# A change to a kernel

A Trainium2 kernel in raw Bass for eight cores. Each change is traced through the code before it is run; then its result is given, and at the end why.

## The inputs

From the reference program:

~~~python
D_MODEL = 2048
BATCH = 4
SEQ = 2048
DEPTH = 2
DEC_BATCH = 128
DEC_SEQ = 8
PAST_LEN = 16384
PAGE_SIZE = 128
D_POOL = D_MODEL // 4
D_SCONV = 3 * D_MODEL // 8
D_CCONV = D_MODEL - D_POOL - D_SCONV
POOL_WINDOWS = (2, 4, 8, 16)
N_POOL_GROUPS = len(POOL_WINDOWS)
POOL_GROUP = D_POOL // N_POOL_GROUPS
POOL_BUF = max(POOL_WINDOWS) - 1
SCONV_K = 3
CCONV_K = 31
FFN_CONV_K = 3
D_FF = 5632
D_IN = D_POOL + 3 * D_SCONV + 2 * D_CCONV
EPS = 1e-6
kernel_name = "hybrid_pool_shortconv_conformer_decoder_step"
def setup_inputs(seed: int = 0) -> dict:
    key = jax.random.key(seed)
    ks = jax.random.split(key, 24)
    f32 = jnp.float32
    nrm = lambda k, shape, s: jax.random.normal(k, shape, f32) * s
    return {
        "x_prompt": nrm(ks[0], (BATCH, SEQ, D_MODEL), 1.0),
        "x_sample": nrm(ks[1], (DEC_BATCH, DEC_SEQ, D_MODEL), 1.0),
        "state_pool": nrm(ks[2], (DEPTH, DEC_BATCH, POOL_BUF, D_POOL), 1.0),
        "state_sconv": nrm(ks[3], (DEPTH, DEC_BATCH, SCONV_K - 1, D_SCONV), 1.0),
        "state_cconv": nrm(ks[4], (DEPTH, DEC_BATCH, CCONV_K - 1, D_CCONV), 0.5),
        "state_ffn": nrm(ks[5], (DEPTH, DEC_BATCH, FFN_CONV_K - 1, 2 * D_FF), 1.0),
        "norm1_g": 1.0 + nrm(ks[6], (DEPTH, D_MODEL), 0.02),
        "w_in": nrm(ks[7], (DEPTH, D_MODEL, D_IN), D_MODEL ** -0.5),
        "pool_w": nrm(ks[8], (DEPTH, N_POOL_GROUPS, POOL_GROUP, POOL_GROUP), POOL_GROUP ** -0.5),
        "pool_scale": 1.0 + nrm(ks[9], (DEPTH, D_POOL), 0.02),
        "sconv_w": nrm(ks[10], (DEPTH, SCONV_K, D_SCONV), SCONV_K ** -0.5),
        "cconv_w": nrm(ks[11], (DEPTH, CCONV_K, D_CCONV), CCONV_K ** -0.5),
        "cconv_b": nrm(ks[12], (DEPTH, D_CCONV), 0.02),
        "cconv_norm_g": 1.0 + nrm(ks[13], (DEPTH, D_CCONV), 0.02),
        "w_out": nrm(ks[14], (DEPTH, D_MODEL, D_MODEL), D_MODEL ** -0.5),
        "norm2_g": 1.0 + nrm(ks[15], (DEPTH, D_MODEL), 0.02),
        "w_up": nrm(ks[16], (DEPTH, D_MODEL, 2 * D_FF), D_MODEL ** -0.5),
        "ffn_conv_w": nrm(ks[17], (DEPTH, FFN_CONV_K, 2 * D_FF), FFN_CONV_K ** -0.5),
        "w_down": nrm(ks[18], (DEPTH, D_FF, D_MODEL), D_FF ** -0.5),
        "final_norm_g": 1.0 + nrm(ks[19], (D_MODEL,), 0.02),
    }
~~~

## The kernel

This version passes the check below. Parts that the changes do not touch are left out, as marked.

~~~python
from contextlib import ExitStack
import numpy as np
import concourse.bass as bass
import concourse.mybir as mybir
from concourse.bass_utils import run_bass_kernel_spmd
F32 = mybir.dt.float32
BF16 = mybir.dt.bfloat16
AF = mybir.ActivationFunctionType
ALU = mybir.AluOpType
D = 2048
DEPTH = 2
SEQ = 2048
D_POOL, D_SC, D_CC = 512, 768, 768
# ... lines 14 to 23 stand in the diff
NF = 44
ENGS = ("pe", "act", "dve", "pool", "sp")
class Op:
    __slots__ = ("eng", "fn", "deps", "idx", "milestone", "mnum", "is_dma",
                 "dma_sem", "dma_val", "pre_dma_wait")
    def __init__(self, eng, fn):
        self.eng = eng
        self.fn = fn
        self.deps = []
        self.idx = -1
        self.milestone = False
        self.mnum = 0
        self.is_dma = False
        self.dma_sem = None
        self.dma_val = 0
        self.pre_dma_wait = None
class Sched:
    def __init__(self, n_dma_sems=12):
        self.ops = {e: [] for e in ENGS}
        self.res_w = {}
        self.res_r = {}
        self.n_dma_sems = n_dma_sems
        self.dma_count = {e: 0 for e in ENGS}
    def op(self, eng, fn, reads=(), writes=(), dma=False):
# ... lines 48 to 50 left out
        def add(d):
            if d is None:
                return
            if d.is_dma:
                dmadeps[id(d)] = d
            else:
                b = best.get(d.eng)
                if b is None or d.idx > b.idx:
                    best[d.eng] = d
# ... lines 60 to 86 left out
    def emit(self, block_fns, sems, dma_sems):
        plans = {}
        for e in ENGS:
# ... lines 90 to 92 left out
            for o in self.ops[e]:
                waits = []
                if o.pre_dma_wait is not None:
                    s, v = o.pre_dma_wait
                    if known_dma.get(s, 0) < v:
                        known_dma[s] = v
                        waits.append(("dma", s, v))
                for d in o.deps:
                    if d.is_dma:
                        if known_dma.get(d.dma_sem, 0) < d.dma_val:
                            known_dma[d.dma_sem] = d.dma_val
                            waits.append(("dma", d.dma_sem, d.dma_val))
                    else:
# ... lines 106 to 111 left out
                        waits.append(("eng", d))
                plan.append(waits)
# ... lines 114 to 144 left out
def _vec_layout():
    off = {}
    n = 0
    def add(name, c):
        nonlocal n
        off[name] = n
        n += c
# ... lines 152 to 191 left out
def build_program():
    nc = bass.Bass("TRN2", target_bir_lowering=False)
    def din(name, shape):
# ... lines 195 to 201 stand in the diff
    stc_d = din("st_cconv", [DEPTH, 480, D_CC])
    stf_d = din("st_ffn", [DEPTH, 32, 2 * D_FF])
    vecs_d = din("vecs", [128, NV])
# ... lines 205 to 216 stand in the diff
    o_cconv_p = dout("o_cconv_p", [DEPTH, 30, D_CC])
    o_ffn_p = dout("o_ffn_p", [DEPTH, 2, 2 * D_FF])
    o_pool_s = dout("o_pool_s", [DEPTH, 240, D_POOL])
    o_sconv_s = dout("o_sconv_s", [DEPTH, 32, D_SC])
    o_cconv_s = dout("o_cconv_s", [DEPTH, 480, D_CC])
    o_ffn_s = dout("o_ffn_s", [DEPTH, 32, 2 * D_FF])
    S = Sched()
# ... lines 224 to 250 stand in the diff
    class Buf:
        def __init__(self, lo, n):
            self.lo = lo
            self.ap = ar[:, lo:lo + n]
            self.res = seg(lo, lo + n)
# ... lines 256 to 262 stand in the diff
    tailb = [Buf(OX + 512 + 128 * k, 128) for k in range(2)]
    stX = [Buf(OX + 256 * k, 256) for k in range(2)]
    oTX = Buf(OX + 512, 256)
    oPX = Buf(OX + 768, 256)
    pA = es.enter_context(nc.psum_tensor("pA", [128, 1536], F32))
# ... lines 268 to 275 left out
    block = es.enter_context(nc.Block())
    def V(name, c=0, n=1):
# ... lines 278 to 288 stand in the diff
    def wlres(k):
        return [("h", 2 * k), ("h", 2 * k + 1)]
    def ccres(i):
        return [("m", 2 * i), ("m", 2 * i + 1)]
# ... lines 293 to 297 left out
    midq = []
# ... lines 299 to 315 left out
        res = [("w", h) for h in hs]
# ... lines 317 to 322 left out
    def flush_deferred():
        pend = deferred[:]
# ... lines 325 to 331 stand in the diff
        other = "pB" if psn == "pA" else "pA"
        mids = midq[:]
        midq.clear()
# ... lines 335 to 341 stand in the diff
                    reads=wres + rhs_res(k), writes=[psn])
            for step, fn in mids:
                if j == step:
                    fn(other)
# ... lines 346 to 354 stand in the diff
        if op1 is None:
            S.op("dve", lambda e: e.tensor_scalar(out=out, in0=in0, scalar1=s1, scalar2=None, op0=op0),
                 reads=reads, writes=writes)
        else:
            S.op("dve", lambda e: e.tensor_scalar(out=out, in0=in0, scalar1=s1, scalar2=s2, op0=op0, op1=op1),
                 reads=reads, writes=writes)
    def dve_stt(out, in0, s, in1, reads, writes, op0=ALU.mult, op1=ALU.add):
        S.op("dve", lambda e: e.scalar_tensor_tensor(out=out, in0=in0, scalar=s, in1=in1, op0=op0, op1=op1),
             reads=reads, writes=writes)
    def act(out, in_, func, reads, writes, bias=None, scale=None):
        if bias is not None and scale is not None:
            S.op("act", lambda e: e.activation(out=out, in_=in_, func=func, bias=bias, scale=scale), reads=reads, writes=writes)
        elif bias is not None:
            S.op("act", lambda e: e.activation(out=out, in_=in_, func=func, bias=bias), reads=reads, writes=writes)
        elif scale is not None:
            S.op("act", lambda e: e.activation(out=out, in_=in_, func=func, scale=scale), reads=reads, writes=writes)
        else:
            S.op("act", lambda e: e.activation(out=out, in_=in_, func=func), reads=reads, writes=writes)
# ... lines 373 to 379 stand in the diff
            self.late = None
        def add(self, src, src_res):
# ... lines 382 to 396 stand in the diff
        def drain(self):
            if self.late is not None:
                self.late()
# ... lines 400 to 418 stand in the diff
        tl = [(stg_rot["i"] + j) % 4 for j in range(len(rows))]
        stg_rot["i"] += len(rows)
        for ti, (r0, n) in zip(tl, rows):
# ... lines 422 to 434 left out
        for ti, (r0, n) in zip(tl, rows):
# ... lines 436 to 443 left out
    def store_tail(src_ap, ncols, src_res, dst_ap):
        def go():
            ck = next_c()
            cres = ("pC", ck)
            S.op("pe", lambda e: e.transpose(out=pC[0:ncols, ck * 512: ck * 512 + 128], in_=src_ap, identity=identF[:]),
                 reads=list(src_res) + ["identF"], writes=[cres])
            b = tailb[tstate["i"] % 2]
            tstate["i"] += 1
            act(b.ap[0:ncols, :], pC[0:ncols, ck * 512: ck * 512 + 128], AF.Copy, [cres], b.res)
# ... lines 453 to 467 stand in the diff
    for b in E:
        zero(b.ap, b.res)
    S.op("dve", lambda e: e.memset(onesF.ap, 1.0), writes=onesF.res)
    S.op("dve", lambda e: e.memset(ssq.ap, 1.0), writes=ssq.res)
    def x_load(ti):
        src, r0, n, col0 = tiles[ti]
        xi, xr = xin[ti % NXI], xin_res[ti % NXI]
        S.op("sp", lambda e: e.dma_start(out=xi[0:n, :], in_=src[r0:r0 + n, :]), writes=xr, dma=True)
    def x_turn(ti):
        src, r0, n, col0 = tiles[ti]
# ... lines 478 to 480 left out
        for half in range(2):
            psn = next_ps()
            ps = PS[psn]
            for j in range(8):
                kc = half * 8 + j
                S.op("pe", lambda e, ps=ps, j=j, kc=kc: e.transpose(
# ... lines 487 to 501 stand in the diff
        act(ssq.ap[:, 0:nt], ssq.ap[:, 0:nt], AF.Sqrt, ssq.res + ["epsT"], ssq.res, bias=epsT[:], scale=1.0 / D)
        S.op("dve", lambda e: e.reciprocal(out=ssq.ap[:, 0:nt], in_=ssq.ap[:, 0:nt]), reads=ssq.res, writes=ssq.res)
        ps = PS[psn]
        for ti, (src, r0, n, col0) in enumerate(tiles):
            dg = tb[1].ap[:, col0:col0 + n]
            dve_ts(dg[0:n, :], identF[0:n, 0:n], ssq.ap[0:n, ti:ti + 1], ssq.res + ["identF"], [("dg", ti)] + (tb[1].res if ti == 0 else []))
# ... lines 508 to 514 stand in the diff
        x_load(ti)
    S.op("sp", lambda e: e.dma_start(out=vecs[:, 16:NV], in_=vecs_d[:, 16:NV]), writes=["vecs"], dma=True)
    S.op("sp", lambda e: e.dma_start(out=cnt[:], in_=cnt_d.rearrange("p (a b) -> p a b", a=4)), writes=["cnt"], dma=True)
    for ti in range(len(tiles)):
        x_turn(ti)
        if ti + NXI < len(tiles):
# ... lines 521 to 529 stand in the diff
        for (d0, dn, e0, sh, er, dr) in parts:
            for i in range(3):
                src = eb.ap[:, e0 + i * sh: e0 + i * sh + dn]
                w = V((wname, l, i), ci)
                d = db.ap[:, d0:d0 + dn]
                if i == 0 and first == "act":
                    continue
                elif i == 0:
                    dve_ts(d, src, w, er + ["vecs"], dr)
                elif hold:
                    held_ops.append(lambda d=d, src=src, w=w, er=er, dr=dr: dve_stt(d, src, w, d, er + ["vecs"] + dr, dr))
                else:
                    dve_stt(d, src, w, d, er + ["vecs"] + dr, dr)
    def mul_r(out, ps_ap, lo, hi, psn, res):
        dve_tt(out, ps_ap, R0[:, lo:hi], ALU.mult, [psn, "R0"], res)
    pre_stats = []
    kslot = {4: 12, 5: 13, 3: 14, 6: 15, 2: 1, 7: 3, 1: 5, 8: 7, 0: 9, 9: 11}
    for i in range(6):
        kslot[10 + i] = 2 * i
# ... lines 549 to 565 stand in the diff
                   vecs[:, o:o + 32].unsqueeze(2).to_broadcast([128, 32, 32]), ALU.mult, ["vecs", "mskB"], slres(2 * i))
        def cconv_spread(i, Eb):
# ... lines 568 to 589 stand in the diff
                w = V(("cw", l, t), i)
                if t == 0:
                    dve_ts(dst, src, w, Eb.part(VS, VS + 608) + ["vecs"], dres, s2=V(("cb", l), i), op1=ALU.add)
# ... lines 593 to 602 stand in the diff
        for i in range(6):
            Eb = E[i % 2]
            Ebf = Eb.ap.bitcast(BF16)
            sg = tb[0]
            if i == 0:
# ... lines 608 to 636 stand in the diff
                taps_matrix(i)
            store_tail(Eb.ap[:, VT_P:VT_P + 30], 30, Eb.part(VT_P, VT_P + 30), o_cconv_p[l, :, i * 128:(i + 1) * 128])
            store_tail(Eb.ap[:, VS + 480:VS + 608], 128, Eb.part(VS, VS + 608), o_cconv_s[l, 22 * 16:30 * 16, i * 128:(i + 1) * 128])
# ... lines 640 to 692 stand in the diff
            sh = 1
# ... lines 694 to 700 stand in the diff
                sh *= 2
                step += 1
# ... lines 703 to 725 stand in the diff
        sconv(3, after_c=[lambda: cc_norm_out(2)], after_h=[lambda: cc_norm_out(3)])
        pool_group(1)
        sconv(4, after_c=[lambda: cc_norm_out(4)], after_h=[lambda: cc_norm_out(5)])
# ... lines 729 to 744 stand in the diff
            v = st.ap.rearrange("p (a b) -> p a b", b=32)
            for side in range(2):
                c0 = side * D_FF + sg * 512
                src = stf_d[l, :, c0:c0 + 512].rearrange("r (ch q c) -> q r ch c", q=4, c=32)
# ... lines 749 to 752 left out
        def ffn_up(f, l=l):
            sg, fi = f // 4, f % 4
            st = stX[sg % 2]
            stv = st.ap.rearrange("p (a b) -> p a b", b=32)
            oT3 = oTX.ap.rearrange("p (a b) -> p a b", b=32)
            oP3 = oPX.ap.rearrange("p (a b) -> p a b", b=32)
            if fi == 0 and (sg + 1) * 4 < NF:
                ffn_state_load(sg + 1)
            for side in range(2):
                uc = side * NF + f
                ch = side * 4 + fi
                Eb = E[ectr["i"] % 3]
# ... lines 765 to 800 stand in the diff
                    dss = o_ffn_s[l, :, c0:c0 + 512].rearrange("r (ch q c) -> q r ch c", q=4, c=32)
                    dsp = o_ffn_p[l, :, c0:c0 + 512].rearrange("r (ch q c) -> q r ch c", q=4, c=32)
# ... lines 803 to 809 left out
        def last_weights(k):
            r0 = (LASTF[0] + k) * 128
            S.op("pool", lambda e: e.dma_start(out=wl(k), in_=w_down_d[DEPTH - 1, r0:r0 + 128, :]), writes=wlres(k), dma=True)
# ... lines 813 to 831 stand in the diff
        nxt = ("n1g", l + 1) if l + 1 < DEPTH else None
# ... lines 833 to 845 left out
    f0, nf = LASTF
# ... lines 847 to 857 stand in the diff
        sa, sb_, sr = R0[:, 4 * ti:4 * ti + 1], R0[:, 4 * ti + 1:4 * ti + 2], R0[:, 4 * ti + 2:4 * ti + 3]
        def bank(b, lo, hi, ps=ps, ck=ck):
            return ps[:, b * 512 + lo:b * 512 + hi] if b < 3 else pC[:, ck * 512 + lo:ck * 512 + hi]
# ... lines 861 to 867 stand in the diff
            m = (f0 + k) % 16
# ... lines 869 to 896 left out
def kernel(**inp):
    inp = {k: np.asarray(v) for k, v in inp.items()}
# ... lines 899 to 901 left out
    vecs = _pack_vecs(inp)
    ident = np.eye(128, dtype=np.float32)
    fng_rows = np.ascontiguousarray(np.broadcast_to(inp["final_norm_g"].astype(np.float32), (128, D)))
# ... lines 905 to 918 stand in the diff
            "st_cconv": np.stack([_jmajor(inp["state_cconv"][l, sl]) for l in range(DEPTH)]),
            "st_ffn": np.stack([_jmajor(inp["state_ffn"][l, sl]) for l in range(DEPTH)]),
            "vecs": vecs,
# ... lines 922 to 927 stand in the diff
            "w_up": inp["w_up"],
            "w_down": inp["w_down"],
        }
        in_maps.append(m)
    res = run_bass_kernel_spmd(nc, in_maps, core_ids=list(range(NCORES)))
    R = res.results
    B = 4
    y_prompt = np.zeros((B, SEQ, D), np.float32)
# ... lines 936 to 944 left out
    for c in range(NCORES):
        b, half = c // 2, c % 2
# ... lines 947 to 955 stand in the diff
                new_cconv_p[l, b] = r["o_cconv_p"][l]
# ... lines 957 to 965 left out
~~~

## The check

Each version is built for the chip and then run in the instruction-level simulator with its race detector on. The run must end, and the outputs must be finite and agree with the reference within bounds. A version can fail by a data race, a semaphore race, a deadlock, NaN or inf, wrong values, a read of memory that it has not written, or a refusal by the build. The simulator fills memory that was never written with NaN and refuses most reads of bytes that still belong to an earlier tile.

## Change 1, to the kernel above

~~~diff
--- before.py
+++ after.py
@@ -14,10 +14,14 @@
 D_FF = 5632
 D_IN = 4352
 EPS = 1e-6
-NP = 1056
+NIN = [1072, 1040]
+NOUT = [1042, 1040]
+XOFF = [0, 2]
+NX = NIN[0]
+NY = NOUT[1]
 NS = 128
-T = NP + NS
-BLKS = [(0, 512), (512, 512), (1024, 160)]
+TH = NIN[0] + NS
+W = NOUT[0] + NS
 NCORES = 8
 WSLOTS = 5
 FGS = [[(0, 11), (11, 11), (22, 11), (33, 5), (38, 6)], [(0, 11), (11, 11), (22, 11), (33, 7), (40, 4)]]
@@ -195,7 +199,7 @@
         return nc.dram_tensor(name, list(shape), F32, kind="ExternalInput").ap()
     def dout(name, shape):
         return nc.dram_tensor(name, list(shape), F32, kind="ExternalOutput").ap()
-    xp_d = din("xp", [NP, D])
+    xp_d = din("xp", [NX, D])
     xs_d = din("xs", [NS, D])
     stp_d = din("st_pool", [DEPTH, 240, D_POOL])
     sts_d = din("st_sconv", [DEPTH, 32, D_SC])
@@ -205,12 +209,13 @@
     cnt_d = din("cnt", [128, 4 * 16])
     fng_d = din("fng_rows", [128, D])
     ident_d = din("ident", [128, 128])
+    live_d = din("live", [128, 1])
     w_in_d = din("w_in", [DEPTH, D, D_IN])
     pool_w_d = din("pool_w", [DEPTH, 4, 128, 128])
     w_out_d = din("w_out", [DEPTH, D, D])
     w_up_d = din("w_up", [DEPTH, D, 2 * D_FF])
     w_down_d = din("w_down", [DEPTH, D_FF, D])
-    yp_d = dout("yp", [NP, D])
+    yp_d = dout("yp", [NY, D])
     ys_d = dout("ys", [NS, D])
     o_pool_p = dout("o_pool_p", [DEPTH, 15, D_POOL])
     o_sconv_p = dout("o_sconv_p", [DEPTH, 2, D_SC])
@@ -224,27 +229,28 @@
     es = ExitStack()
     def sb(name, shape, dt):
         return es.enter_context(nc.sbuf_tensor("sb_" + name, shape, dt))
-    xT = sb("xT", [128, 16, T], F32)
-    hT = sb("hT", [128, 16, T], BF16)
-    mixR = sb("mix", [128, 16 * T], BF16)
+    xT = sb("xT", [128, 16, W], F32)
+    hT = sb("hT", [128, 16, TH], BF16)
+    mixR = sb("mix", [128, 16 * W], BF16)
     mixF = mixR[:].bitcast(F32)
     NHALF = 2 * WSLOTS
     wr = sb("wr", [128, NHALF * 8, 128], BF16)
     vecs = sb("vecs", [128, NV], F32)
-    R0 = sb("R0", [128, T], F32)
+    R0 = sb("R0", [128, TH], F32)
     identF = sb("identF", [128, 128], F32)
     onesB = sb("onesB", [128, 128], BF16)
     epsT = sb("epsT", [128, 1], F32)
+    live = sb("live", [128, 1], F32)
     mskB = sb("mskB", [128, 32], BF16)
     cnt = sb("cnt", [128, 4, 16], F32)
     poolw = sb("poolw", [128, 4, 128], BF16)
-    EW = 1218
-    OX = 3 * EW + 2 * T
+    EW = 1204
+    OX = 3 * EW + 2 * TH
     AW = OX + 1024
-    PW = 1439
+    PW = 1425
     ar = sb("ar", [128, AW], F32)
-    FS = 2 + NP
-    CUTS = sorted(set([FS, EW + FS, 2 * EW + FS, 3 * EW + NP, 3 * EW + T + NP, 0, EW, 2 * EW, 3 * EW, 3 * EW + T, OX, AW, PW, 2 * PW, 3 * PW, 3 * PW + 16]
+    CUTS = sorted(set([k * EW + 2 + n for k in range(3) for n in NOUT] + [3 * EW + k * TH + n for k in range(2) for n in NOUT]
+                      + [0, EW, 2 * EW, 3 * EW, 3 * EW + TH, OX, AW, PW, 2 * PW, 3 * PW, 3 * PW + 16]
                       + [OX + 128 * i for i in range(8)] + [D, D + 1024]))
     def seg(lo, hi):
         return [("ar", a) for a, b in zip(CUTS, CUTS[1:]) if a < hi and b > lo]
@@ -256,7 +262,7 @@
         def part(self, a, b):
             return seg(self.lo + a, self.lo + b)
     E = [Buf(k * EW, EW) for k in range(3)]
-    tb = [Buf(3 * EW + k * T, T) for k in range(2)]
+    tb = [Buf(3 * EW + k * TH, TH) for k in range(2)]
     PE_ = [Buf(k * PW, PW) for k in range(3)]
     f16b = Buf(3 * PW, 16)
     stg = [Buf(OX + 128 * k, 128) for k in range(4)]
@@ -278,11 +284,11 @@
         o = VOFF[name] + c
         return vecs[:, o:o + n]
     def slot(m):
-        return mixR[:, m * T:(m + 1) * T]
+        return mixR[:, m * W:(m + 1) * W]
     def slres(m):
         return [("m", m)] if m < 12 else [("m", m, t) for t in range(4)]
     def ccf(i):
-        return mixF[:, i * T:(i + 1) * T]
+        return mixF[:, i * W:(i + 1) * W]
     LASTF = FGS[-1][-1]
     def wl(k):
         return hT[:, 2 * k:2 * k + 2, :].rearrange("p a b -> p (a b)")[:, 0:D]
@@ -325,7 +331,9 @@
         deferred.clear()
         for f in pend:
             f()
-    def chunk(src_ap, nk, order, rhs_fn, rhs_res):
+    def blks(n):
+        return [(c, min(512, n - c)) for c in range(0, n, 512)]
+    def chunk(src_ap, nk, order, rhs_fn, rhs_res, width):
         base, wres = wload(src_ap, nk)
         psn = next_ps()
         ps = PS[psn]
@@ -335,7 +343,7 @@
         pend = deferred[:]
         deferred.clear()
         for j, k in enumerate(order):
-            for (c0, n) in BLKS:
+            for (c0, n) in blks(width):
                 S.op("pe", lambda e, j=j, k=k, c0=c0, n=n: e.matmul(
                     ps[:, c0:c0 + n], lhsT=wr[:, base + k, :], rhs=rhs_fn(k)[:, c0:c0 + n],
                     start=(j == 0), stop=(j == nk - 1)),
@@ -346,9 +354,9 @@
         for f in pend:
             f()
         return psn
-    def proj(wd, l, col0):
+    def proj(wd, l, col0, width):
         return chunk(wcols(wd, l, 0, 16, col0), 16, range(16),
-                     lambda k: hT[:, k, :], lambda k: [("h", k)])
+                     lambda k: hT[:, k, :], lambda k: [("h", k)], width)
     def dve_tt(out, in0, in1, op, reads, writes):
         S.op("dve", lambda e: e.tensor_tensor(out=out, in0=in0, in1=in1, op=op), reads=reads, writes=writes)
     def dve_ts(out, in0, s1, reads, writes, s2=None, op0=ALU.mult, op1=None):
@@ -373,7 +381,8 @@
     def zero(ap, res):
         S.op("dve", lambda e: e.memset(ap, 0.0), writes=res)
     class SumSq:
-        def __init__(self, n, acc, sqs, fin, fin_res):
+        def __init__(self, n, acc, sqs, fin, fin_res, width):
+            self.width = width
             self.n, self.acc, self.sqs = n, acc, sqs
             self.fin, self.fin_res = fin, fin_res
             self.i = 0
@@ -382,15 +391,15 @@
             i = self.i
             self.i += 1
             if i == 0:
-                act(self.acc.ap[:, 0:T], src, AF.Square, src_res, self.acc.res)
+                act(self.acc.ap[:, 0:self.width], src, AF.Square, src_res, self.acc.res)
                 return
             q = self.sqs[i % len(self.sqs)]
             if len(self.sqs) == 1:
                 self.drain()
-            act(q.ap[:, 0:T], src, AF.Square, src_res, q.res)
+            act(q.ap[:, 0:self.width], src, AF.Square, src_res, q.res)
             last = i == self.n - 1
             self.drain()
-            self.late = lambda: dve_tt(self.fin if last else self.acc.ap[:, 0:T], self.acc.ap[:, 0:T], q.ap[:, 0:T], ALU.add,
+            self.late = lambda: dve_tt(self.fin if last else self.acc.ap[:, 0:self.width], self.acc.ap[:, 0:self.width], q.ap[:, 0:self.width], ALU.add,
                                        self.acc.res + q.res, self.fin_res if last else self.acc.res)
             if last:
                 self.drain()
@@ -400,19 +409,19 @@
                 self.late = None
         def finish(self, psn, out, out_res, inv_n):
             ps = PS[psn]
-            for (c0, n) in BLKS:
+            for (c0, n) in blks(self.width):
                 S.op("pe", lambda e, c0=c0, n=n: e.matmul(ps[:, c0:c0 + n], lhsT=onesB[:], rhs=self.fin[:, c0:c0 + n],
                                                           start=True, stop=True),
                      reads=self.fin_res + ["onesB"], writes=[psn])
-            act(out, ps[:, 0:T], AF.Ln, [psn, "epsT"], out_res, bias=epsT[:], scale=inv_n)
+            act(out, ps[:, 0:self.width], AF.Ln, [psn, "epsT"], out_res, bias=epsT[:], scale=inv_n)
             act(out, out, AF.Exp, out_res, out_res, scale=-0.5)
-    def norm_sum():
-        return SumSq(16, tb[1], [E[0], E[1]], E[2].ap.bitcast(BF16)[:, 0:T], E[2].res)
-    def h_part(gname, c):
-        act(hT[:, c, :], xT[:, c, :], AF.Copy, [("x", c), "vecs"], [("h", c)], scale=V(gname, c))
-    def add_x(psn, dc):
+    def norm_sum(width):
+        return SumSq(16, tb[1], [E[0], E[1]], E[2].ap.bitcast(BF16)[:, 0:width], E[2].res, width)
+    def h_part(gname, c, x0, width):
+        act(hT[:, c, 0:width], xT[:, c, x0:x0 + width], AF.Copy, [("x", c), "vecs"], [("h", c)], scale=V(gname, c))
+    def add_x(psn, dc, x0, width):
         ps = PS[psn]
-        dve_tt(xT[:, dc, :], ps[:, 0:T], xT[:, dc, :], ALU.add, [psn, ("x", dc)], [("x", dc)])
+        dve_tt(xT[:, dc, x0:x0 + width], ps[:, 0:width], xT[:, dc, x0:x0 + width], ALU.add, [psn, ("x", dc)], [("x", dc)])
     held = []
     def state_load(src, nrows):
         rows = [(r, min(120, nrows - r)) for r in range(0, nrows, 120)]
@@ -453,15 +462,17 @@
             S.op("act", lambda e: e.dma_start(out=dst_ap, in_=b.ap[0:ncols, :]), reads=b.res, dma=True)
         deferred.append(go)
     S.op("sp", lambda e: e.dma_start(out=identF[:], in_=ident_d), writes=["identF"], dma=True)
+    S.op("act", lambda e: e.dma_start(out=live[:], in_=live_d), writes=["live"], dma=True)
     S.op("dve", lambda e: e.memset(onesB[:], 1.0), writes=["onesB"])
     S.op("dve", lambda e: e.memset(epsT[:], EPS), writes=["epsT"])
     dve_tt(E[0].ap[:, 0:32], identF[:, 0:32], identF[:, 32:64], ALU.add, ["identF"], E[0].res)
     dve_tt(E[0].ap[:, 32:64], identF[:, 64:96], identF[:, 96:128], ALU.add, ["identF"] + E[0].res, E[0].res)
     dve_tt(mskB[:], E[0].ap[:, 0:32], E[0].ap[:, 32:64], ALU.add, E[0].res, ["mskB"])
     NXI = 4
-    xin = [mixF[:, 4 * k * (T // 2):4 * k * (T // 2) + D] for k in range(NXI)]
+    xin = [mixF[:, 4 * k * (W // 2):4 * k * (W // 2) + D] for k in range(NXI)]
     xin_res = [[r for j in range(4) for r in slres(4 * k + j)] for k in range(NXI)]
-    tiles = [(xp_d, i * 128, 128, i * 128) for i in range(8)] + [(xp_d, 1024, 32, 1024), (xs_d, 0, 128, NP)]
+    tiles = [(xp_d, i * 128, 128, i * 128) for i in range(8)] + [(xp_d, 1024, NX - 1024, 1024), (xs_d, 0, 128, NX)]
+    XCUT = NX - NOUT[0]
     onesF = Buf(OX + 768, 128)
     ssq = Buf(OX + 896, 16)
     xjunk = E[2].ap.bitcast(BF16)[:, 0:D]
@@ -487,15 +498,22 @@
                     out=ps[:, j * 128: j * 128 + n], in_=xi[0:n, kc * 128:(kc + 1) * 128], identity=identF[0:n, 0:n]),
                     reads=xr + ["identF"], writes=[psn])
             src_v = ps[:, 0:1024].rearrange("p (a b) -> p a b", a=8)[:, :, 0:n]
-            dst_v = xT[:, half * 8:(half + 1) * 8, col0:col0 + n]
+            cut = max(XCUT - col0, 0)
+            dst_v = xT[:, half * 8:(half + 1) * 8, col0 + cut - XCUT:col0 + n - XCUT]
+            if cut:
+                gv = V(("n1g", 0), half * 8, 8).unsqueeze(2).to_broadcast([128, 8, cut])
+                dve_tt(hT[:, half * 8:(half + 1) * 8, col0:col0 + cut], src_v[:, :, 0:cut], gv, ALU.mult, [psn, "gain"],
+                       [("h", c) for c in range(half * 8, half * 8 + 8)])
+                src_v = src_v[:, :, cut:n]
             if half == 0:
                 act(dst_v, src_v, AF.Copy, [psn], [("xt", ti, half)])
             else:
                 S.op("dve", lambda e, dst_v=dst_v, src_v=src_v: e.tensor_copy(out=dst_v, in_=src_v), reads=[psn], writes=[("xt", ti, half)])
         for half in (1, 0):
-            xv = xT[:, half * 8:(half + 1) * 8, col0:col0 + n]
-            gv = V(("n1g", 0), half * 8, 8).unsqueeze(2).to_broadcast([128, 8, n])
-            dve_tt(hT[:, half * 8:(half + 1) * 8, col0:col0 + n], xv, gv, ALU.mult, [("xt", ti, half), "gain"],
+            cut = max(XCUT - col0, 0)
+            xv = xT[:, half * 8:(half + 1) * 8, col0 + cut - XCUT:col0 + n - XCUT]
+            gv = V(("n1g", 0), half * 8, 8).unsqueeze(2).to_broadcast([128, 8, n - cut])
+            dve_tt(hT[:, half * 8:(half + 1) * 8, col0 + cut:col0 + n], xv, gv, ALU.mult, [("xt", ti, half), "gain"],
                    [("h", c) for c in range(half * 8, half * 8 + 8)])
     def x_rms(psn):
         nt = len(tiles)
@@ -508,7 +526,7 @@
             S.op("pe", lambda e, dg=dg, n=n, col0=col0: e.matmul(
                 ps[:, col0:col0 + n], lhsT=onesF.ap[0:n, :], rhs=dg[0:n, :], start=True, stop=True),
                 reads=[("dg", ti)] + onesF.res, writes=[psn])
-        act(R0[:], ps[:, 0:T], AF.Copy, [psn] + tb[1].res, ["R0"])
+        act(R0[:], ps[:, 0:TH], AF.Copy, [psn] + tb[1].res, ["R0"])
     x_load(0)
     S.op("sp", lambda e: e.dma_start(out=vecs[:, 0:16], in_=vecs_d[:, 0:16]), writes=["gain"], dma=True)
     for ti in range(1, NXI):
@@ -521,9 +539,10 @@
             x_load(ti + NXI)
     midq.append((9, x_rms))
     held_ops = []
-    def conv3(db, eb, s_off, wname, l, ci, first, hold=False):
-        parts = ((0, NP, 0, 1, eb.part(0, s_off), db.part(0, NP)),
-                 (NP, NS, s_off, 16, eb.part(s_off, s_off + 160), db.part(NP, T)))
+    def conv3(db, eb, np_, wname, l, ci, first, hold=False):
+        s_off = 2 + np_
+        parts = ((0, np_, 0, 1, eb.part(0, s_off), db.part(0, np_)),
+                 (np_, NS, s_off, 16, eb.part(s_off, s_off + 160), db.part(np_, np_ + NS)))
         if first == "act":
             for (d0, dn, e0, sh, er, dr) in parts:
                 act(db.ap[:, d0:d0 + dn], eb.ap[:, e0:e0 + dn], AF.Copy, er + ["vecs"], dr, scale=V((wname, l, 0), ci))
@@ -549,17 +568,20 @@
     ahead.extend(mixer_states(0))
     state_load(*ahead.pop(0))
     for l in range(DEPTH):
+        NI, NO, x0 = NIN[l], NOUT[l], XOFF[l]
+        TI, TO, cut = NI + NS, NO + NS, NI - NO
         S.op("pool", lambda e, l=l: e.dma_start(out=poolw[:], in_=pool_w_d[l].rearrange("g c d -> c g d")),
              writes=["poolw"], dma=True)
         def mid_stats():
             if pre_stats:
                 st = pre_stats.pop()
-                midq.append((7, lambda psn: st.finish(psn, R0[:], ["R0"], 1.0 / D)))
+                midq.append((7, lambda psn: st.finish(psn, R0[:, 0:st.width], ["R0"], 1.0 / D)))
         o4 = D_POOL + 3 * D_SC
         VT_P, VS = 544, 576
-        csum = SumSq(6, tb[1], [E[2]], slot(15), slres(15))
-        XL = NP + 28
+        csum = SumSq(6, tb[1], [E[2]], slot(15)[:, 0:TO], slres(15), TO)
+        XL = NO + 28
         XS = [slot(12 + j)[:, 0:XL] for j in range(4)]
+        pad = 30 - cut
         def taps_matrix(i, l=l):
             o = VOFF[("cwp", l)] + 32 * i
             dve_tt(slot(2 * i)[:, 0:1024].rearrange("p (a b) -> p a b", b=32), mskB[:].unsqueeze(1).to_broadcast([128, 32, 32]),
@@ -568,22 +590,22 @@
             Ebf = Eb.ap.bitcast(BF16)
             for j in range(4):
                 for t in range(4):
-                    S.op("sp", lambda e, j=j, t=t: e.dma_start(
+                    S.op("sp", lambda e, j=j, t=t, XS=XS, XL=XL: e.dma_start(
                         out=XS[j][32 * t:32 * t + 32, :], in_=Ebf[32 * j:32 * j + 32, t:t + XL]),
                         reads=Eb.part(0, VT_P), writes=[("m", 12 + j, t)], dma=True)
         def cconv_pe(psn, i, l=l):
             ps = PS[psn]
             wt = slot(2 * i)[:, 0:1024].rearrange("p (a b) -> p a b", b=32)
-            for (c0, n) in ((0, 512), (512, 512), (1024, NP - 1024)):
+            for (c0, n) in blks(NO):
                 for q in range(8):
                     for j in range(4):
-                        S.op("pe", lambda e, c0=c0, n=n, q=q, j=j: e.matmul(
+                        S.op("pe", lambda e, c0=c0, n=n, q=q, j=j, XS=XS: e.matmul(
                             ps[32 * j:32 * j + 32, c0:c0 + n], lhsT=wt[:, 8 * j + q, :],
                             rhs=XS[j][:, 4 * q + c0:4 * q + c0 + n], start=(q == 0), stop=(q == 7)),
                             reads=slres(2 * i) + slres(12 + j), writes=[psn])
-            act(ccf(i)[:, 0:NP], ps[:, 0:NP], AF.Identity, [psn, "vecs"], ccres(i), bias=V(("cb", l), i))
+            act(ccf(i)[:, 0:NO], ps[:, 0:NO], AF.Identity, [psn, "vecs"], ccres(i), bias=V(("cb", l), i))
         def cconv_sample(i, Eb, t0, t1, l=l):
-            dst = ccf(i)[:, NP:T]
+            dst = ccf(i)[:, NO:TO]
             dres = [("ccs", i)] + (slres(2 * i + 1) if t0 == 0 else [])
             for t in range(t0, t1):
                 src = Eb.ap[:, VS + t * 16: VS + t * 16 + NS]
@@ -593,10 +615,10 @@
                 else:
                     dve_stt(dst, src, w, dst, Eb.part(VS, VS + 608) + ["vecs"] + dres, dres)
         def cconv_sq(i, csum=csum):
-            csum.add(ccf(i), ccres(i) + [("ccs", i)])
+            csum.add(ccf(i)[:, 0:TO], ccres(i) + [("ccs", i)])
         for b in E[:2]:
             zero(b.ap[:, 0:16], b.res)
-            zero(b.ap[:, 543:544], b.res)
+            zero(b.ap[:, (30 + NO) // 2:(30 + NO) // 2 + 1], b.res)
         if l > 0:
             for k in range(6):
                 taps_matrix(k)
@@ -608,29 +630,30 @@
                 mid_stats()
             elif i > 1:
                 midq.append((8, lambda psn, i=i: cconv_pe(psn, i - 2)))
-            psn = proj(w_in_d, l, o4 + D_CC + i * 128)
+            psn = proj(w_in_d, l, o4 + D_CC + i * 128, TI)
             ps = PS[psn]
             if i > 1:
                 cconv_spread(i - 1, E[(i - 1) % 2])
             pc, cres = load_state_T()
             act(Eb.ap[:, VS:VS + 480], pc, AF.Copy, cres, Eb.part(VS, VS + 608))
+            sga = sg.ap[:, 0:TI]
             if i == 0 and l > 0:
-                act(sg.ap, ps[:, 0:T], AF.Copy, [psn], sg.res)
-                dve_tt(sg.ap, sg.ap, R0[:], ALU.mult, sg.res + ["R0"], sg.res)
+                act(sga, ps[:, 0:TI], AF.Copy, [psn], sg.res)
+                dve_tt(sga, sga, R0[:, 0:TI], ALU.mult, sg.res + ["R0"], sg.res)
             else:
-                mul_r(sg.ap, ps[:, 0:T], 0, T, psn, sg.res)
-            act(sg.ap, sg.ap, AF.Sigmoid, sg.res, sg.res)
-            dve_tt(sg.ap, sg.ap, R0[:], ALU.mult, sg.res + ["R0"], sg.res)
+                mul_r(sga, ps[:, 0:TI], 0, TI, psn, sg.res)
+            act(sga, sga, AF.Sigmoid, sg.res, sg.res)
+            dve_tt(sga, sga, R0[:, 0:TI], ALU.mult, sg.res + ["R0"], sg.res)
             if i > 0:
                 cconv_sample(i - 1, E[(i - 1) % 2], 22, 31)
             if i > 1:
                 cconv_sq(i - 2)
-            psn = proj(w_in_d, l, o4 + i * 128)
+            psn = proj(w_in_d, l, o4 + i * 128, TI)
             ps = PS[psn]
             vres = Eb.part(0, VT_P)
-            dve_tt(Ebf[:, 30:30 + NP], ps[:, 0:NP], sg.ap[:, 0:NP], ALU.mult, [psn] + sg.res, vres)
-            dve_tt(Eb.ap[:, VS + 480:VS + 608], ps[:, NP:T], sg.ap[:, NP:T], ALU.mult, [psn] + sg.res, Eb.part(VS, VS + 608))
-            dve_tt(Eb.ap[:, VT_P:VT_P + 30], ps[:, NP - 30:NP], sg.ap[:, NP - 30:NP], ALU.mult, [psn] + sg.res, Eb.part(VT_P, VT_P + 30))
+            dve_tt(Ebf[:, pad:pad + NI], ps[:, 0:NI], sg.ap[:, 0:NI], ALU.mult, [psn] + sg.res, vres)
+            dve_tt(Eb.ap[:, VS + 480:VS + 608], ps[:, NI:TI], sg.ap[:, NI:TI], ALU.mult, [psn] + sg.res, Eb.part(VS, VS + 608))
+            dve_tt(Eb.ap[:, VT_P:VT_P + 30], ps[:, NI - 30:NI], sg.ap[:, NI - 30:NI], ALU.mult, [psn] + sg.res, Eb.part(VT_P, VT_P + 30))
             if i == 0:
                 cconv_spread(0, Eb)
             if l == 0:
@@ -640,53 +663,58 @@
             cconv_sample(i, Eb, 0, 22)
         def cc_norm_out(i, l=l):
             yt = E[2]
-            dve_stt(yt.ap[:, 0:T], ccf(i), V(("cg", l), i), tb[1].ap, ccres(i) + [("ccs", i)] + tb[1].res + ["vecs"], yt.res,
+            dve_stt(yt.ap[:, 0:TO], ccf(i)[:, 0:TO], V(("cg", l), i), tb[1].ap[:, 0:TO], ccres(i) + [("ccs", i)] + tb[1].res + ["vecs"], yt.res,
                     op1=ALU.mult)
-            act(slot(2 * i), yt.ap[:, 0:T], AF.Silu, yt.res, ccres(i))
+            act(slot(2 * i)[:, 0:TO], yt.ap[:, 0:TO], AF.Silu, yt.res, ccres(i))
         o1 = D_POOL
-        SS_OFF = 2 + NP
+        SS_OFF = 2 + NO
         def sconv(i, after_c=(), after_h=(), l=l):
             Eb = E[i % 2]
             g = tb[0]
             if i == 0:
                 midq.append((8, lambda psn: cconv_pe(psn, 4)))
-            psn = proj(w_in_d, l, o1 + D_SC + i * 128)
+            psn = proj(w_in_d, l, o1 + D_SC + i * 128, TI)
             if i == 0:
                 cconv_spread(5, E[1])
-            zero(Eb.ap[:, 0:2], Eb.part(0, SS_OFF))
+            if cut == 0:
+                zero(Eb.ap[:, 0:2], Eb.part(0, SS_OFF))
             ps = PS[psn]
             pc, cres = load_state_T()
             sres = Eb.part(SS_OFF, SS_OFF + 160)
             act(Eb.ap[:, SS_OFF:SS_OFF + 32], pc, AF.Copy, cres, sres)
-            mul_r(g.ap, ps[:, 0:T], 0, T, psn, g.res)
-            dve_tt(g.ap, g.ap, R0[:], ALU.mult, g.res + ["R0"], g.res)
+            ga = g.ap[:, 0:TI]
+            mul_r(ga, ps[:, 0:TI], 0, TI, psn, g.res)
+            dve_tt(ga, ga, R0[:, 0:TI], ALU.mult, g.res + ["R0"], g.res)
             for f in after_c:
                 f()
-            psn = proj(w_in_d, l, o1 + 2 * D_SC + i * 128)
+            psn = proj(w_in_d, l, o1 + 2 * D_SC + i * 128, TI)
             ps = PS[psn]
-            dve_tt(Eb.ap[:, 2:2 + NP], ps[:, 0:NP], g.ap[:, 0:NP], ALU.mult, [psn] + g.res, Eb.part(0, SS_OFF))
-            dve_tt(Eb.ap[:, SS_OFF + 32:SS_OFF + 160], ps[:, NP:T], g.ap[:, NP:T], ALU.mult, [psn] + g.res, sres)
-            store_tail(Eb.ap[:, NP:NP + 2], 2, Eb.part(0, SS_OFF), o_sconv_p[l, :, i * 128:(i + 1) * 128])
+            a0 = max(cut - 2, 0)
+            dve_tt(Eb.ap[:, 2 + NO - (NI - a0):2 + NO], ps[:, a0:NI], g.ap[:, a0:NI], ALU.mult, [psn] + g.res, Eb.part(0, SS_OFF))
+            dve_tt(Eb.ap[:, SS_OFF + 32:SS_OFF + 160], ps[:, NI:TI], g.ap[:, NI:TI], ALU.mult, [psn] + g.res, sres)
+            store_tail(Eb.ap[:, NO:NO + 2], 2, Eb.part(0, SS_OFF), o_sconv_p[l, :, i * 128:(i + 1) * 128])
             store_tail(Eb.ap[:, SS_OFF + 128:SS_OFF + 160], 32, sres, o_sconv_s[l, :, i * 128:(i + 1) * 128])
-            conv3(g, Eb, SS_OFF, "sw", l, i, "dve")
-            dve_tt(g.ap, g.ap, R0[:], ALU.mult, g.res + ["R0"], g.res)
+            conv3(g, Eb, NO, "sw", l, i, "dve")
+            dve_tt(g.ap[:, 0:TO], g.ap[:, 0:TO], R0[:, cut:TI], ALU.mult, g.res + ["R0"], g.res)
             for f in after_h:
                 f()
-            psn = proj(w_in_d, l, o1 + i * 128)
+            psn = proj(w_in_d, l, o1 + i * 128, TI)
             ps = PS[psn]
-            dve_tt(slot(kslot[4 + i]), ps[:, 0:T], g.ap, ALU.mult, [psn] + g.res, slres(kslot[4 + i]))
-        P_OFF, PS_OFF = 15, 15 + NP
+            dve_tt(slot(kslot[4 + i])[:, 0:TO], ps[:, cut:TI], g.ap[:, 0:TO], ALU.mult, [psn] + g.res, slres(kslot[4 + i]))
+        P_OFF, PS_OFF = 15, 15 + NO
         def pool_group(g, l=l):
             kwin = (2, 4, 8, 16)[g]
             E0, E1, E2 = PE_
-            psn = proj(w_in_d, l, g * 128)
-            zero(E0.ap[:, 0:P_OFF], E0.res)
+            psn = proj(w_in_d, l, g * 128, TI)
+            a0 = max(cut - P_OFF, 0)
+            if cut == 0:
+                zero(E0.ap[:, 0:P_OFF], E0.res)
             ps = PS[psn]
             pc, cres = load_state_T()
             act(E0.ap[:, PS_OFF:PS_OFF + 240], pc, AF.Copy, cres, E0.res)
-            mul_r(E0.ap[:, P_OFF:P_OFF + NP], ps[:, 0:NP], 0, NP, psn, E0.res)
-            mul_r(E0.ap[:, PS_OFF + 240:PS_OFF + 368], ps[:, NP:T], NP, T, psn, E0.res)
-            store_tail(E0.ap[:, P_OFF + NP - 15:P_OFF + NP], 15, E0.res, o_pool_p[l, :, g * 128:(g + 1) * 128])
+            mul_r(E0.ap[:, P_OFF + NO - (NI - a0):P_OFF + NO], ps[:, a0:NI], a0, NI, psn, E0.res)
+            mul_r(E0.ap[:, PS_OFF + 240:PS_OFF + 368], ps[:, NI:TI], NI, TI, psn, E0.res)
+            store_tail(E0.ap[:, P_OFF + NO - 15:P_OFF + NO], 15, E0.res, o_pool_p[l, :, g * 128:(g + 1) * 128])
             store_tail(E0.ap[:, PS_OFF + 240:PS_OFF + 368], 128, E0.res, o_pool_s[l, 7 * 16:15 * 16, g * 128:(g + 1) * 128])
             cur = E0
             others = [E1, E2]
@@ -694,7 +722,7 @@
             step = 0
             while sh < kwin:
                 nxt = others[step % 2]
-                dve_tt(nxt.ap[:, sh:P_OFF + NP], cur.ap[:, sh:P_OFF + NP], cur.ap[:, 0:P_OFF + NP - sh], ALU.add, cur.res, nxt.res)
+                dve_tt(nxt.ap[:, sh:P_OFF + NO], cur.ap[:, sh:P_OFF + NO], cur.ap[:, 0:P_OFF + NO - sh], ALU.add, cur.res, nxt.res)
                 dve_tt(nxt.ap[:, PS_OFF + sh * 16:PS_OFF + 368], cur.ap[:, PS_OFF + sh * 16:PS_OFF + 368],
                        cur.ap[:, PS_OFF:PS_OFF + 368 - sh * 16], ALU.add, cur.res, nxt.res)
                 cur = nxt
@@ -703,23 +731,24 @@
             d = slot(kslot[g])
             dr = slres(kslot[g])
             inv = 1.0 / kwin
-            dve_stt(d[:, 0:NP], cur.ap[:, P_OFF:P_OFF + NP], inv, E0.ap[:, P_OFF:P_OFF + NP], cur.res + E0.res, dr, op1=ALU.subtract)
-            dve_stt(d[:, NP:T], cur.ap[:, PS_OFF + 240:PS_OFF + 368], inv, E0.ap[:, PS_OFF + 240:PS_OFF + 368],
+            dve_stt(d[:, 0:NO], cur.ap[:, P_OFF:P_OFF + NO], inv, E0.ap[:, P_OFF:P_OFF + NO], cur.res + E0.res, dr, op1=ALU.subtract)
+            dve_stt(d[:, NO:TO], cur.ap[:, PS_OFF + 240:PS_OFF + 368], inv, E0.ap[:, PS_OFF + 240:PS_OFF + 368],
                     cur.res + E0.res, dr, op1=ALU.subtract)
-            dve_tt(f16b.ap, cur.ap[:, P_OFF:P_OFF + 16], cnt[:, g, :], ALU.mult, cur.res + ["cnt"], f16b.res)
-            dve_tt(d[:, 0:16], f16b.ap, E0.ap[:, P_OFF:P_OFF + 16], ALU.subtract, f16b.res + E0.res + dr, dr)
+            c0 = 2 - x0
+            dve_tt(f16b.ap, cur.ap[:, P_OFF + c0:P_OFF + c0 + 16], cnt[:, g, :], ALU.mult, cur.res + ["cnt"], f16b.res)
+            dve_tt(d[:, c0:c0 + 16], f16b.ap, E0.ap[:, P_OFF + c0:P_OFF + c0 + 16], ALU.subtract, f16b.res + E0.res + dr, dr)
             def pool_mm(psn2):
                 ps2 = PS[psn2]
-                for (c0, n) in BLKS:
+                for (c0, n) in blks(TO):
                     S.op("pe", lambda e, c0=c0, n=n: e.matmul(ps2[:, c0:c0 + n], lhsT=poolw[:, g, :], rhs=d[:, c0:c0 + n],
                                                               start=True, stop=True),
                          reads=["poolw"] + dr, writes=[psn2])
-                act(d, ps2[:, 0:T], AF.Copy, [psn2, "vecs"], dr, scale=V(("psc", l), g))
+                act(d[:, 0:TO], ps2[:, 0:TO], AF.Copy, [psn2, "vecs"], dr, scale=V(("psc", l), g))
             deferred.append(lambda: midq.append((7, pool_mm)))
         sconv(0, after_c=[lambda: cconv_sample(5, E[1], 22, 31), lambda: cconv_sq(4)],
               after_h=[lambda: midq.append((8, lambda psn: cconv_pe(psn, 5)))])
         sconv(1, after_c=[lambda: cconv_sq(5)],
-              after_h=[lambda: midq.append((8, lambda psn: csum.finish(psn, tb[1].ap, tb[1].res, 1.0 / D_CC)))])
+              after_h=[lambda: midq.append((8, lambda psn: csum.finish(psn, tb[1].ap[:, 0:TO], tb[1].res, 1.0 / D_CC)))])
         pool_group(3)
         sconv(2, after_c=[lambda: cc_norm_out(0)], after_h=[lambda: cc_norm_out(1)])
         pool_group(2)
@@ -729,16 +758,18 @@
         pool_group(0)
         sconv(5)
         order = [10 + i for i in range(6)] + [0, 1, 2, 3] + [4 + i for i in range(6)]
-        nsum = norm_sum()
+        nsum = norm_sum(TO)
         for dc in range(16):
             psn = chunk(wcols(w_out_d, l, 0, 16, dc * 128), 16, order,
-                        lambda k: slot(kslot[k]), lambda k: slres(kslot[k]))
-            add_x(psn, dc)
-            nsum.add(xT[:, dc, :], [("x", dc)])
-            h_part(("n2g", l), dc)
+                        lambda k: slot(kslot[k]), lambda k: slres(kslot[k]), TO)
+            add_x(psn, dc, x0, TO)
+            if l == 0:
+                dve_ts(xT[:, dc, 0:2], xT[:, dc, 0:2], live[:], [("x", dc), "live"], [("x", dc)])
+            nsum.add(xT[:, dc, x0:x0 + TO], [("x", dc)])
+            h_part(("n2g", l), dc, x0, TO)
         pre_stats.append(nsum)
         FG = FGS[l]
-        FS_OFF = 2 + NP
+        FS_OFF = 2 + NO
         ectr = {"i": 0}
         def ffn_state_load(sg):
             st = stX[sg % 2]
@@ -765,36 +796,36 @@
                 ectr["i"] += 1
                 first = f == 0 and side == 0
                 pres, sres = Eb.part(0, FS_OFF), Eb.part(FS_OFF, FS_OFF + 160)
-                S.op("dve", lambda e, Eb=Eb, ch=ch: e.transpose(out=Eb.ap[:, FS_OFF:FS_OFF + 32], in_=stv[:, ch, :]),
+                S.op("dve", lambda e, Eb=Eb, ch=ch, FS_OFF=FS_OFF: e.transpose(out=Eb.ap[:, FS_OFF:FS_OFF + 32], in_=stv[:, ch, :]),
                      reads=st.res, writes=sres)
                 if ectr["i"] <= 3:
                     zero(Eb.ap[:, 0:2], pres)
                 if first:
                     mid_stats()
-                psn = proj(w_up_d, l, side * D_FF + f * 128)
+                psn = proj(w_up_d, l, side * D_FF + f * 128, TO)
                 ps = PS[psn]
-                ev, es_ = Eb.ap[:, 2:2 + NP], Eb.ap[:, FS_OFF + 32:FS_OFF + 160]
+                ev, es_ = Eb.ap[:, 2:2 + NO], Eb.ap[:, FS_OFF + 32:FS_OFF + 160]
                 if f == 0:
-                    act(ev, ps[:, 0:NP], AF.Copy, [psn], pres)
-                    act(es_, ps[:, NP:T], AF.Copy, [psn], sres)
-                    dve_tt(ev, ev, R0[:, 0:NP], ALU.mult, pres + ["R0"], pres)
-                    dve_tt(es_, es_, R0[:, NP:T], ALU.mult, sres + ["R0"], sres)
+                    act(ev, ps[:, 0:NO], AF.Copy, [psn], pres)
+                    act(es_, ps[:, NO:TO], AF.Copy, [psn], sres)
+                    dve_tt(ev, ev, R0[:, 0:NO], ALU.mult, pres + ["R0"], pres)
+                    dve_tt(es_, es_, R0[:, NO:TO], ALU.mult, sres + ["R0"], sres)
                 else:
-                    mul_r(ev, ps[:, 0:NP], 0, NP, psn, pres)
-                    mul_r(es_, ps[:, NP:T], NP, T, psn, sres)
-                S.op("dve", lambda e, Eb=Eb, ch=ch: e.transpose(out=oT3[:, ch, :], in_=Eb.ap[:, FS_OFF + 128:FS_OFF + 160]),
+                    mul_r(ev, ps[:, 0:NO], 0, NO, psn, pres)
+                    mul_r(es_, ps[:, NO:TO], NO, TO, psn, sres)
+                S.op("dve", lambda e, Eb=Eb, ch=ch, FS_OFF=FS_OFF: e.transpose(out=oT3[:, ch, :], in_=Eb.ap[:, FS_OFF + 128:FS_OFF + 160]),
                      reads=sres, writes=oTX.res)
-                S.op("dve", lambda e, Eb=Eb, ch=ch: e.transpose(out=oP3[:, ch, :], in_=Eb.ap[:, 2 + NP - 32:2 + NP]),
+                S.op("dve", lambda e, Eb=Eb, ch=ch, NO=NO: e.transpose(out=oP3[:, ch, :], in_=Eb.ap[:, 2 + NO - 32:2 + NO]),
                      reads=pres, writes=oPX.res)
                 hold = f == NF - 1 and side == 1
-                conv3(tb[side], Eb, FS_OFF, "fw", l, uc, "act", hold)
+                conv3(tb[side], Eb, NO, "fw", l, uc, "act", hold)
                 if side == 0:
-                    act(tb[0].ap, tb[0].ap, AF.Silu, tb[0].res, tb[0].res)
+                    act(tb[0].ap[:, 0:TO], tb[0].ap[:, 0:TO], AF.Silu, tb[0].res, tb[0].res)
             m = f % 16
             if hold:
-                held_ops.append(lambda: dve_tt(slot(m), tb[0].ap, tb[1].ap, ALU.mult, tb[0].res + tb[1].res, slres(m)))
+                held_ops.append(lambda: dve_tt(slot(m)[:, 0:TO], tb[0].ap[:, 0:TO], tb[1].ap[:, 0:TO], ALU.mult, tb[0].res + tb[1].res, slres(m)))
             else:
-                dve_tt(slot(m), tb[0].ap, tb[1].ap, ALU.mult, tb[0].res + tb[1].res, slres(m))
+                dve_tt(slot(m)[:, 0:TO], tb[0].ap[:, 0:TO], tb[1].ap[:, 0:TO], ALU.mult, tb[0].res + tb[1].res, slres(m))
             if fi == 3:
                 for side in range(2):
                     c0 = side * D_FF + sg * 512
@@ -813,19 +844,19 @@
         def ffn_down(g, nxt, l=l):
             f0, nf = FG[g]
             last = g == len(FG) - 1 and l + 1 < DEPTH
-            ns = norm_sum() if last else None
+            ns = norm_sum(NIN[1] + NS) if last else None
             for dc in range(16):
                 if l == DEPTH - 1 and g == len(FG) - 2 and 8 <= dc < 8 + LASTF[1]:
                     last_weights(dc - 8)
                 psn = chunk(w_down_d[l, f0 * 128:(f0 + nf) * 128, dc * 128:(dc + 1) * 128].rearrange("(kc p) c -> p kc c", p=128),
-                            nf, range(nf), lambda k: slot((f0 + k) % 16), lambda k: slres((f0 + k) % 16))
-                add_x(psn, dc)
+                            nf, range(nf), lambda k: slot((f0 + k) % 16), lambda k: slres((f0 + k) % 16), TO)
+                add_x(psn, dc, x0, TO)
                 if held_ops:
                     held_ops.pop(0)()
                 if last:
-                    ns.add(xT[:, dc, :], [("x", dc)])
+                    ns.add(xT[:, dc, XOFF[1]:W], [("x", dc)])
                     if nxt is not None:
-                        h_part(nxt, dc)
+                        h_part(nxt, dc, XOFF[1], W - XOFF[1])
             if last:
                 pre_stats.append(ns)
         ffn_state_load(0)
@@ -847,11 +878,11 @@
     gB = Buf(0, D)
     tjunk = Buf(D, 1024)
     jb = tjunk.ap.bitcast(BF16)
-    yb = [(mixF[:, j * (T // 2):j * (T // 2) + D], [r for q in range(4) for r in slres(j + q)]) for j in (0, 12)]
+    yb = [(mixF[:, j * (W // 2):j * (W // 2) + D], [r for q in range(4) for r in slres(j + q)]) for j in (0, 12)]
     S.op("sp", lambda e: e.dma_start(out=gB.ap, in_=fng_d), writes=gB.res, dma=True)
     PS2 = [(pA, "pA", 0), (pB, "pB", 1)]
-    for ti, (src, r0, n, col0) in enumerate(tiles[:8] + tiles[9:] + tiles[8:9]):
-        dst = yp_d if src is xp_d else ys_d
+    otiles = [(yp_d, i * 128, 128, i * 128) for i in range(8)] + [(ys_d, 0, 128, NY), (yp_d, 1024, NY - 1024, 1024)]
+    for ti, (dst, r0, n, col0) in enumerate(otiles):
         ps, psn, ck = PS2[ti % 2]
         cres = ("pC", ck)
         yv, yr = yb[ti % 2]
@@ -861,7 +892,7 @@
         for dc in range(16):
             b = dc // 4
             S.op("pe", lambda e, b=b, dc=dc, bank=bank, n=n, col0=col0: e.matmul(
-                bank(b, (dc % 4) * 128, (dc % 4) * 128 + 128)[0:n, :], lhsT=xT[:, dc, col0:col0 + n], rhs=identF[:],
+                bank(b, (dc % 4) * 128, (dc % 4) * 128 + 128)[0:n, :], lhsT=xT[:, dc, XOFF[1] + col0:XOFF[1] + col0 + n], rhs=identF[:],
                 start=(dc % 4 == 0), stop=False, is_transpose=True, skip_group_check=True),
                 reads=[("x", dc), "identF"], writes=[psn if b < 3 else cres])
         for k in range(nf):
@@ -905,14 +936,19 @@
     in_maps = []
     for c in range(NCORES):
         b, half = c // 2, c % 2
-        t0 = 0 if half == 0 else SEQ - NP
+        t0 = 0 if half == 0 else SEQ - NY
         cnt = np.zeros((128, 4, 16), np.float32)
         for g, k in enumerate((2, 4, 8, 16)):
             for t in range(16):
                 cnt[:, g, t] = 1.0 / min(t0 + t + 1, k)
         sl = slice(16 * c, 16 * c + 16)
+        xp = np.zeros((NX, D), np.float32)
+        if half == 0:
+            xp[NX - NY:] = inp["x_prompt"][b, 0:NY]
+        else:
+            xp[:] = inp["x_prompt"][b, SEQ - NX:]
         m = {
-            "xp": np.ascontiguousarray(inp["x_prompt"][b, t0:t0 + NP]),
+            "xp": xp,
             "xs": _jmajor(inp["x_sample"][sl]),
             "st_pool": np.stack([_jmajor(inp["state_pool"][l, sl]) for l in range(DEPTH)]),
             "st_sconv": np.stack([_jmajor(inp["state_sconv"][l, sl]) for l in range(DEPTH)]),
@@ -922,6 +958,7 @@
             "cnt": cnt.reshape(128, 64),
             "fng_rows": fng_rows,
             "ident": ident,
+            "live": np.full((128, 1), half, np.float32),
             "w_in": inp["w_in"],
             "pool_w": inp["pool_w"],
             "w_out": inp["w_out"],
@@ -947,9 +984,9 @@
         r = R[c]
         sl = slice(16 * c, 16 * c + 16)
         if half == 0:
-            y_prompt[b, 0:NP] = r["yp"]
+            y_prompt[b, 0:NY] = r["yp"]
         else:
-            y_prompt[b, NP:SEQ] = r["yp"][2 * NP - SEQ:]
+            y_prompt[b, NY:SEQ] = r["yp"][2 * NY - SEQ:]
             for l in range(DEPTH):
                 new_pool_p[l, b] = r["o_pool_p"][l]
                 new_sconv_p[l, b] = r["o_sconv_p"][l]
~~~

### Trace

1. Hunks in order.
- Constants: NIN 1072/1040, NOUT 1042/1040, NX 1072, NY 1040, TH 1200, W 1170; T, NP, BLKS removed.
- `xp_d` [1072, D], `yp_d` [1040, D], new input `live_d`.
- SBUF: `xT` and `mixR` width 1170, `hT` and `R0` 1200, new `sb("live")`; EW 1204, PW 1425, OX 6012, AW 7036, new CUTS.
- `tb`, `slot`, `ccf` widths; `blks`; width arguments on `chunk`, `proj`, `SumSq`, `h_part`, `add_x`.
- `live` DMA on the act queue; `xin`, `tiles`, XCUT 30; `x_turn` splits tile 0; `x_rms` copies 1200 columns.
- `conv3` takes `np_`; per layer NI, NO, TI, TO, cut, pad.
- cconv, sconv, pool offsets; `live` multiply on `xT[:, dc, 0:2]`; FFN widths; `ffn_down` norm; `otiles`; host padding and slicing.

2. Space per partition: xT 74880, hT 38400, mix 37440, R0 4800, ar 28144, sum 183664 bytes. The old sum is 75776 + 37888 + 37888 + 4736 + 28184 = 184472. The new layout is 808 bytes smaller and `live` adds 4. The SBUF name becomes "sb_live", distinct from the DRAM name. PSUM widths reach 1200, inside 1536.

3. Layer numbers. l=0: NI 1072, NO 1042, TI 1200, TO 1170, cut 30, pad 0, x0 0. l=1: NI = NO = 1040, TI = TO = 1168, cut 0, pad 30, x0 2. XOFF[1] + 1168 = 1170 = W, and `norm_sum(NIN[1] + NS)` is 1168, matching `xT[:, dc, 2:W]`.

4. `x_turn`. Tile 0: cut 30, `dst_v` = xT columns 0:98, `hT` 0:30 comes from PSUM times gain. That DVE read of `psn` stands beside the ACT copy of the same banks for half 0. Two engines reading one bank and quadrant collide, as the Trainium skill, PSUM — Partial Sum Buffer, states. Whether `Sched.op` orders two readers of `psn` is in lines 60 to 86, left out. The "gain" DMA is traced before the `x_turn` loop. Tile 8 has n 48 and goes to xT 994:1042; the sample tile goes to 1042:1170. `xin[3]` starts at 12·585 = 7020 and ends at 9068, within slots 12 to 15 (7020:9360). In `x_rms`, `dg` spans tb[1] up to column 1200, and the matmul blocks 1024:1072 and 1072:1200 stay in bank 2.

5. cconv at l=0. `cconv_spread` reads `Ebf[.., t:t+XL]` with XL 1070, so up to bf16 index 1072. Writes cover `Ebf[0:1072]`, and the zero at fp32 column 536 covers bf16 1072:1074. At l=1, XL is 1068 and reads end at 1070; writes cover 30:1070, the zero at column 535 covers 1070:1072, and `zero(b.ap[:, 0:16])` covers the pad. All lie below VT_P 544. `cconv_pe` reads XS up to 28 + 1042 = 1070 = XL. Output j uses inputs j to j+30, aligned with xT column j = input j+30. VS + 608 = 1184 fits in EW 1204. `ccf(i)[:, 0:NO]` and `[:, NO:TO]` together cover what `cconv_sq` reads.

6. sconv at l=0: a0 = 28, destination `2+1042-1044` = 0 to 1044, source ps 28:1072, 1044 columns each. The skipped zero is covered by that write. SS_OFF + 160 = 1204 = EW. `R0[:, 30:1200]` and `ps[:, 30:1200]` are 1170 wide. At l=1 the zero runs and the write covers 2:1042.

7. Pool at l=0: a0 = 15, destination 0:1057, source 15:1072. PS_OFF + 368 = 1425 = PW. `f16b` ends at 4291, below tb[1] at 4812. `c0` = 2 at l=0: xT column 2 is input 32, token 0 on half 0. On half 1 t0 = 1008 gives 1/k. At l=1 `c0` = 0. The loop variable `c0` in `pool_mm` is local to it.

8. The closures. `S.op` stores `fn` and `emit` runs it later, so a lambda that reads a per-layer name directly sees the l=1 value. `cconv_spread`, `cconv_pe` and the FFN transposes bind XS, XL, FS_OFF, NO as defaults. Helpers `act`, `dve_tt`, `dve_stt` receive finished APs. `midq` entries run during a later `chunk`; the last `pool_mm` is queued in sconv(5)'s first proj and run in its second, in the same layer. `held_ops` fill at f = 43 and pop in `ffn_down` within the layer at l=0; the lines 833 to 869 that handle the last layer are left out. In `chunk` the lambda calls `rhs_fn(k)` late, and that reads no per-layer name.

9. Padding on half 0. Zero rows give ssq 0, Sqrt of eps, a finite R0, and zero h. After w_out the columns 0:2 are multiplied by `live` = 0, so the norm sees zero and the FFN halo input is zero, as the reference needs. `nsum.add` and `h_part` follow the multiply through ("x", dc). Layer 1 starts at column 2, the true token 0, with zero pads. `live` is written by the DMA under "live" and read under the same name.

10. Halo on half 1. xT column 0 is token 1006. Mixer output at l=0 is exact from there, since 30 earlier inputs are present. The FFN conv zeroes before column 0, so columns 0 and 1 are wrong and column 2, token 1008, is exact. Layer 1 mixer is exact from column 30 and its FFN from column 32, token 1040. The host takes `yp[2*1040-2048:]` = row 32 onward, which is token 1040. Tail states come from the last columns and are exact.

11. Resource names in the FFN. At l=1 FS_OFF = 1042 and 1044 are both cuts, so `part(0,1042)` and `part(1042,1202)` are disjoint and cover their bytes. At l=0 FS_OFF + 160 = 1204. The zeros at `Eb[0:2]` persist, as `ev` starts at 2. `db.part` splits at 1040 or 1042, both cuts. Slots are written 0:TO and read 0:TO by `blks(TO)`.

12. Final phase. `yb[1]` covers 7020:9068 in slots 12 to 15. `wl(k)` takes 2048 of 2400 bf16. xT reads at 2 + col0 end at 2+1040+128 = 1170. The w_down `lhsT` lines after `m = (f0 + k) % 16` are left out; with `col0` in slot coordinates the sample block at NY = 1040 equals NO of layer 1, and the short tile is 1024:1040. No printed line there still uses T or NP.

13. Weighing. Indices, coverage and the halo arithmetic all close. The one open item is the new DVE read of `psn` in `x_turn` next to the ACT copy of the same banks for tile 0, half 0. Both ops list `psn` only under `reads`. `ps[:, 0:1024]` spans banks 0 and 1 on all partitions, and the DVE op reads columns 0:30 of each 128 block while ACT reads 30:128. In the old printed code each PSUM result has a single reading engine: half 0 ACT, half 1 DVE, and `if f == 0` uses ACT alone for the PSUM reads. No printed line orders the two readers, and `res_w` and `res_r` suggest only write-based edges. Both wait on the same last transpose and so start together. The forecast is a PSUM bank conflict at the first tile, ahead of anything else; a pass needs a reader ordering in the unseen lines.

Verdict before the run: it fails with a data race (chance of passing: 42 in 100).

### Result

The version failed with a data race.

~~~text
PsumBankConflict: PSUM bank conflict (core 0): DVE READ(pA) and the earlier Activation READ(pA) both use PSUM bank 0, partitions 0-31, and nothing orders them: the earlier instruction is Activation instruction #3 and engine DVE is only synchronized with Activation instructions through #0.
Prior Instruction I-20487 : ACT Activation out=[dt.float32@sb_xT_set:[[18720, 128], [1170, 8], [1, 98]]] in=[dt.float32@pA_set+30:[[1536, 128], [128, 8], [1, 98]], 0, 1, 0] func=ActivationFunctionType.Copy  update:S[s_act]++1
Current Instruction I-22492 : DVE TensorTensor out=[dt.bfloat16@sb_hT_set:[[19200, 128], [1200, 8], [1, 30]]] in=[dt.float32@pA_set:[[1536, 128], [128, 8], [1, 30]], dt.float32@sb_vecs_set:[[1416, 128], [1, 8], [0, 30]]] op=AluOpType.mult  update:S[s_dve]++1
~~~

## Trying a fix

Steps 4 and 13 found it. The message's DVE TensorTensor is the 30-column `hT` product and its Activation the 98-column copy, both out of pA in tile 0, half 0. One reading engine per PSUM result, as elsewhere in `x_turn`, makes queue order sufficient.

~~~diff
--- before.py
+++ after.py
@@ -506,5 +506,5 @@
                        [("h", c) for c in range(half * 8, half * 8 + 8)])
                 src_v = src_v[:, :, cut:n]
-            if half == 0:
+            if half == 0 and not cut:
                 act(dst_v, src_v, AF.Copy, [psn], [("xt", ti, half)])
             else:
~~~

Only tile 0 has a nonzero `cut`, so its half 0 now takes the `tensor_copy` branch that half 1 already uses, and both reads of pA run on DVE. The next writer of pA still waits through `psn`, and the later product still reads `("xt", ti, half)`. No space or semaphore is added. The remaining risk is a second fault hidden behind this early stop, likely in left-out lines of the final phase; the printed widths and halo arithmetic close. Chance of passing: 86 in 100.

The patched version passed the check.

The run confirms that one reading engine for tile 0's first half clears the conflict, and that nothing hidden behind it fails in the simulator; the patched version was not run on a chip. The patch cures the fault: ACT no longer reads that half's PSUM result, so only DVE does. That the next writer of pA waits for the DVE reads through `psn` rests on `Sched.op` lines that are left out; the simulator reported no conflict there. The change is otherwise kept, and no other printed place needs mending.

## Why change 1 failed

The rule that decides the case is in the Trainium skill, PSUM — Partial Sum Buffer: two engines may not use one bank × quadrant at once, reads against reads and disjoint columns included. Before the change each `half` in `x_turn` had one reading engine, so no order between readers was needed. By the skill page a chip is harmed too: overlapping reads raise `PSUM_COLLISION` (status 1004) and mostly return wrong data (not run on a chip).

The trace in hindsight. Step 4 spotted the pair and step 13 decided on it. Both left open what the left-out `Sched.op` lines do; the message settles that two readers of `psn` are not ordered. Step 13's "each PSUM result has a single reading engine" is a claim about the old printed code; the final phase's reads are left out, so it shows nothing there. Its "start together" is not shown; DVE also waits on "gain". Step 12 rested on left-out `lhsT` lines, step 8, for where `held_ops` pop, on the left-out lines 833 to 845 (it calls lines 833 to 869 left out, but 846 to 868 are printed, in part in the diff). The patched version differs from the failing one in one line only, so the index, coverage and halo arithmetic held in the simulator.

To carry over. When a change adds a reader of a PSUM result, check which engine already reads that bank × quadrant and whether anything orders the two; disjoint columns and read-only declarations do not separate them.
